# A change to a kernel

A Trainium2 kernel in Tile. Each change is traced through the code before it is run; then its result is given, and at the end why.

## The inputs

From the reference program:

~~~python
D_MODEL = 2048
BATCH = 1
SEQ = 256
DEPTH = 2
N_EVEN = (DEPTH + 1) // 2
N_ODD = DEPTH // 2
SSD_WIDTH = D_MODEL
SSD_HEAD_DIM = 64
SSD_HEADS = SSD_WIDTH // SSD_HEAD_DIM
SSD_GROUPS = 4
SSD_STATE = 128
SSD_CONV = 4
SSD_CHUNK = 256
SSD_CONV_DIM = SSD_WIDTH + 2 * SSD_GROUPS * SSD_STATE
ATT_HEADS = 16
ATT_HEAD_DIM = 128
ATT_WIDTH = ATT_HEADS * ATT_HEAD_DIM
MOBA_BLOCK = 256
MOBA_TOPK = 3
MOBA_Q_CHUNK = 64
ROPE_THETA = 500000.0
ROPE_DIM = ATT_HEAD_DIM // 4
_Z_END = SSD_WIDTH
_XBC_END = _Z_END + SSD_CONV_DIM
_DT_END = _XBC_END + SSD_HEADS
_Q_END = _DT_END + ATT_WIDTH
_K_END = _Q_END + ATT_WIDTH
_V_END = _K_END + ATT_WIDTH
IN0_WIDTH = _V_END + ATT_WIDTH
SPLITS0 = (_Z_END, _XBC_END, _DT_END, _Q_END, _K_END, _V_END)
MIX0_WIDTH = SSD_WIDTH + ATT_WIDTH
S5_WIDTH = D_MODEL
S5_GROUP = 16
S5_GROUPS = S5_WIDTH // S5_GROUP
S5_STATE = 64
S5_SCAN_CHUNK = 128
S5_C_STD = 0.5
DEEPNORM_ALPHA = (2 * DEPTH) ** 0.25
DEEPNORM_BETA = (8 * DEPTH) ** -0.25
~~~

The reference program's inputs, by name, type and shape:

~~~text
x: float32 [1, 256, 2048]
in0_w: float32 [1, 2048, 13344]
conv_w: float32 [1, 4, 3072]
conv_b: float32 [1, 3072]
dt_bias: float32 [1, 32]
a_log: float32 [1, 32]
ssd_d: float32 [1, 32]
ssd_norm_g: float32 [1, 2048]
out0_w: float32 [1, 4096, 2048]
in1_w: float32 [1, 2048, 4096]
s5_lam_re: float32 [1, 128, 64]
s5_lam_im: float32 [1, 128, 64]
s5_log_dt: float32 [1, 128]
s5_b_re: float32 [1, 128, 64, 16]
s5_b_im: float32 [1, 128, 64, 16]
s5_c_re: float32 [1, 128, 16, 64]
s5_c_im: float32 [1, 128, 16, 64]
s5_d: float32 [1, 2048]
glu_w: float32 [1, 2048, 4096]
out1_w: float32 [1, 2048, 2048]
ln_g: float32 [2, 2048]
ln_b: float32 [2, 2048]
~~~

## The kernel

This version passes the check below. Parts that the changes do not touch are left out, as marked.

~~~python
import math
from collections import deque
from contextlib import ExitStack
import numpy as np
import concourse.bass as bass
from concourse import mybir
F32 = mybir.dt.float32
F32R = mybir.dt.float32r
AF = mybir.ActivationFunctionType
OP = mybir.AluOpType
PSUM = bass.MemoryType.PSUM
DRAM = bass.MemoryType.DRAM
P = 128
S = 256
D = 2048
KT = D // P
UK = 2
CU = KT // UK
# ... lines 19 to 25 stand in the diff
MAGIC = 12582912.0
PI_C1 = 6.28125
PI_C2 = float(np.float16(2 * math.pi - PI_C1))
PI_C3 = 2 * math.pi - PI_C1 - PI_C2
PI_LIM = 3.1415925
SLOT = np.array([[8 * (q // 4) + 4 * (q % 2) + 2 * ((q // 2 % 2) ^ h) + q // 2 % 2 for q in range(64)] for h in range(2)])
GORDER = [16 * h + p + 8 * i for h in range(8) for p in range(8) for i in range(2)]
class Pair(list):
    def __init__(self, both, parts):
        super().__init__(parts)
        self.both = both
CONST = {}
PARAM = {}
def _fields(table, spec):
    at = 0
# ... lines 41 to 44 left out
NCONST = _fields(CONST, [("ident", 128), ("causal", 256), ("tril", 128), ("shift", 384),
# ... lines 46 to 48 left out
def _constants():
# ... lines 50 to 54 left out
    put("ident", np.eye(P, dtype=np.float32))
# ... lines 56 to 70 left out
    cos, sin = np.cos(ang).astype(np.float32).T, np.sin(ang).astype(np.float32).T
# ... lines 72 to 75 left out
def _chunk(w):
    k, n = w.shape
    return w.reshape(k // (UK * P), UK, P, n // 512, 512).transpose(3, 0, 2, 1, 4).reshape(-1, P, UK * 512)
def _layout(inp):
# ... lines 80 to 83 left out
    a["xt"] = np.ascontiguousarray(x.T.reshape(KT, P, S).transpose(1, 0, 2))
# ... lines 85 to 90 left out
    a["wdt"] = np.ascontiguousarray(dt.reshape(KT, P, 32).transpose(1, 0, 2))
# ... lines 92 to 97 left out
    tail = list(range(16, 32)) + list(range(16))
    a["wo0"] = np.concatenate([_chunk(w[tail if c == 3 else order, :, 512 * c : 512 * c + 512].reshape(4096, 512)) for c in range(4)], 0)
# ... lines 100 to 102 left out
    first = [0, 1, 2, 3, 4, 5, 8, 9, 10, 11, 12, 13, 6, 7, 14, 15]
    w = _chunk(w.reshape(D, 4096))
    a["wglu"] = np.concatenate([w[first], w[16:]], 0)
# ... lines 106 to 112 left out
    put("convw", f["conv_w"][0].T.reshape(24, P, 4)[ft].transpose(1, 0, 2))
    put("convb", f["conv_b"][0].reshape(24, P)[ft].T)
    put("normg", f["ssd_norm_g"][0].reshape(16, P).T)
    put("ln0g", f["ln_g"][0].reshape(16, P).T)
    put("ln0b", f["ln_b"][0].reshape(16, P).T)
# ... lines 118 to 120 left out
    def two(m):
        m = np.broadcast_to(m, (128, 64))[GORDER]
        dup = np.concatenate([m.T, m.T], 0)
# ... lines 124 to 128 left out
    put("s5d", np.broadcast_to(d, (64, 2, 16, 4)).reshape(64, P).T)
# ... lines 130 to 138 left out
def trunk(tc, io, out):
    nc = tc.nc
    V, A, G, T = nc.vector, nc.scalar, nc.gpsimd, nc.tensor
# ... lines 142 to 145 left out
    with ExitStack() as top:
        enter = top.enter_context
        cst = enter(tc.tile_pool(name="cst", bufs=1))
        slot = enter(tc.tile_pool(name="slot", bufs=1))
        st = enter(tc.tile_pool(name="st", bufs=4))
# ... lines 151 to 153 left out
        pt = cst.tile([P, NPARAM], F32, name="params")
        def C(name):
            lo, hi = CONST[name]
            return ct[:, lo:hi]
        def PR(name):
            lo, hi = PARAM[name]
            return pt[:, lo:hi]
        ident = C("ident")
        def aux():
            return auxp.tile([P, 512], F32, tag="aux", name=nm("aux"))
        def big(tag, shape, dt=F32):
            return slot.tile(shape, dt, tag=tag, name=nm(tag))
        units = []
        for name in ("wi0", "wo0", "wi1", "wglu", "wo1"):
            units += [io[name][i] for i in range(io[name].shape[0])]
        ready = {}
        nsplit = [0]
        early = {}
        last = {}
        keep = [None, range(0)]
        def split_to(i):
            while nsplit[0] <= min(i, len(units) - 1):
                n = nsplit[0]
                if n in early:
                    early.pop(n)()
                raw = st.tile([P, UK, 512], F32, tag="raw", name=nm("raw"))
                if n == 0:
                    wh = st.tile([P, UK, 512], F32R, tag="wh", name=nm("wh"))
                    wl = st.tile([P, UK, 512], F32R, tag="wl", name=nm("wl"))
                    for k in range(UK):
                        xpart(k)
                        nc.sync.dma_start(raw[:, k, :], units[n][:, k * 512 : k * 512 + 512])
                        A.activation(wh[:, k, :], raw[:, k, :], AF.Copy)
                        V.tensor_tensor(wl[:, k, :], raw[:, k, :], wh[:, k, :].bitcast(F32), op=OP.subtract)
                    ready[n] = (wh, wl)
                    nsplit[0] += 1
                    continue
                nc.sync.dma_start(raw.rearrange("p k n -> p (k n)"), units[n])
                pool, th, tl = (keep[0], f"wh{n % 8}", f"wl{n % 8}") if n in keep[1] else (st, "wh", "wl")
                wh = pool.tile([P, UK, 512], F32R, tag=th, name=nm("wh"))
                last["a"] = A.activation(wh, raw, AF.Copy)
                wl = pool.tile([P, UK, 512], F32R, tag=tl, name=nm("wl"))
                last["v"] = V.tensor_tensor(wl, raw, wh.bitcast(F32), op=OP.subtract)
                ready[n] = (wh, wl)
                nsplit[0] += 1
        jobs = deque()
        back = deque()
# ... lines 201 to 221 stand in the diff
            both = main.tile([P, 2, 512], F32, tag=f"m{turnno[0] % 2}", name=nm("main"))
            return Pair(both, [both[:, o, :] for o in range(2)])
        def xmm(ps, o, wpair, j, hk, start, stop):
            (xh, xl), k = hk
            wh, wl = wpair
# ... lines 227 to 247 stand in the diff
                    prelude(u)
# ... lines 249 to 255 stand in the diff
                    for j, o in steps:
                        xmm(ps, o, wpair, j, hl(u * UK + j), u == 0 and j == 0, last and j == UK - 1)
                unit[0] += 1
                pump(nu - 1 - u)
            return ps
        def product_pair(hl, between, after):
            pss = [banks(), banks()]
            for lo, hi in ((0, CU - 2), (CU - 2, CU)):
                for n, ps in enumerate(pss):
                    for u in range(lo, hi):
                        split_to(unit[0] + 3)
                        wpair = ready.pop(unit[0])
                        for j in range(UK):
                            for o in range(2):
                                xmm(ps, o, wpair, j, hl(u * UK + j), u == 0 and j == 0, u == CU - 1 and j == UK - 1)
                        unit[0] += 1
                        pump(hi - 1 - u)
                    if hi == CU:
# ... lines 274 to 280 stand in the diff
                wpair = ready.pop(unit[0])
                for j in range(UK):
                    for o in range(2):
                        xmm(ps, o, wpair, j, hl(u * UK + j), u == 0 and j == 0, False)
                unit[0] += 1
                pump(nu - nk - 1 - u)
            drain()
            base = unit[0]
            for o in range(2):
# ... lines 290 to 297 stand in the diff
                    drain()
            for i in range(nk):
                ready.pop(base + i)
# ... lines 301 to 307 stand in the diff
            px = aux()
            for i in range(n):
                T.matmul(px[:64, 0:64], idle, idle, start=i == 0, stop=i == n - 1)
        xh = big("A", [P, KT, S], F32R)
        xl = big("B", [P, KT, S], F32R)
        wb = [dram.tile([P, 1792], F32, name=f"wb{b}") for b in range(16)]
        rho = cst.tile([P, 64], F32, name="rho")
        mr0 = cst.tile([P, 2, 4], F32, name="mr0")
        mr1 = cst.tile([P, 2, 4], F32, name="mr1")
        st0 = cst.tile([P, 2, 4, 6], F32, name="st0")
        st1 = cst.tile([P, 2, 4, 6], F32, name="st1")
        ax = enter(ExitStack())
        auxp = ax.enter_context(tc.tile_pool(name="auxp", bufs=4, space=PSUM))
        with ExitStack() as l0:
            wk = l0.enter_context(tc.tile_pool(name="wk", bufs=1))
            pp = l0.enter_context(tc.tile_pool(name="pp", bufs=1))
# ... lines 324 to 329 left out
            def xpiece(i):
                def go():
                    xr = a4([P, UK, S])
                    nc.sync.dma_start(xr, io["xt"][:, UK * i : UK * i + UK, :])
                    ks = slice(UK * i, UK * i + UK)
                    A.activation(xh[:, ks, :], xr, AF.Copy)
                    V.tensor_tensor(xl[:, ks, :], xr, xh[:, ks, :].bitcast(F32), op=OP.subtract)
# ... lines 337 to 340 left out
            for i in range(1, CU):
                early[i] = xpiece(i)
            def xpart(k):
                xr = a4([P, S])
                nc.sync.dma_start(xr, io["xt"][:, k, :])
                A.activation(xh[:, k, :], xr, AF.Copy)
                V.tensor_tensor(xl[:, k, :], xr, xh[:, k, :].bitcast(F32), op=OP.subtract)
            warm(WARM0)
            def xhl(k):
                return (xh, xl), k
            hdt = {}
            def dt_mm():
                wdt = a4([P, KT, 32])
                nc.sync.dma_start(wdt, io["wdt"])
                wdp = wk.tile([P, KT, 64], F32R, tag="a4", bufs=6, name="wdp")
                A.activation(wdp[:, :, 0:32], wdt, AF.Copy)
                V.tensor_tensor(wdp[:, :, 32:64], wdt, wdp[:, :, 0:32].bitcast(F32), op=OP.subtract)
                pdt = hdt["p"] = aux()[:64, :S]
                for k in range(KT):
                    T.matmul(pdt, wdp[:, k, :], xh[:, k, :], start=k == 0, stop=False, skip_group_check=True)
                    T.matmul(pdt[:32], wdp[:, k, 0:32], xl[:, k, :], start=False, stop=k == KT - 1, skip_group_check=True)
# ... lines 362 to 366 left out
            def dt_jobs():
                h = {}
                def soft1():
                    A.activation(sel, C("sel"), AF.Copy)
# ... lines 371 to 375 left out
                    A.activation(na, hdt["p"][32:64, :], AF.Copy)
                    V.scalar_tensor_tensor(sx, hdt["p"][0:32, :], PR("dtb")[:32, :], na, op0=OP.add, op1=OP.add)
                    V.scalar_tensor_tensor(na, sx, -1.0, sx, op0=OP.mult, op1=OP.min)
                    A.activation(e, na, AF.Exp)
                    V.tensor_scalar(r, e, 2.0, None, op0=OP.add)
                    V.reciprocal(r, r)
                def soft2():
# ... lines 383 to 387 left out
                    for k in range(7, 4, -1):
                        G.tensor_scalar(pl, pl, 1.0 / (2 * k + 1), None, op0=OP.add)
                        G.tensor_tensor(pl, pl, w2, op=OP.mult)
                def soft3():
                    u, w2, pl, dtv = h["e"]
                    for k in range(4, -1, -1):
                        G.tensor_scalar(pl, pl, 1.0 / (2 * k + 1), None, op0=OP.add)
                        G.tensor_tensor(pl, pl, w2 if k else u, op=OP.mult)
                def soft4():
# ... lines 397 to 399 left out
                    V.scalar_tensor_tensor(dtv, pl, 2.0, sx, op0=OP.mult, op1=OP.add)
# ... lines 401 to 404 left out
                    V.tensor_tensor_scan(r, e, na, 0.0, op0=OP.mult, op1=OP.add)
                    A.activation(cumhl[0:32, :], r, AF.Copy)
                    V.tensor_tensor(cumhl[32:64, :], r, cumhl[0:32, :].bitcast(F32), op=OP.subtract)
                def turn():
# ... lines 409 to 411 left out
                    for t in range(2):
                        T.transpose(px[:, t * 32 : t * 32 + 32], dtv[:, t * P : t * P + P], ident[:32, :32])
                        T.transpose(px[:, 64 + t * 32 : 96 + t * 32], r[:, t * P : t * P + P], ident[:32, :32])
                    A.activation(dts.rearrange("p t h -> p (t h)"), px[:, 0:64], AF.Copy)
                    A.activation(cums.rearrange("p t h -> p (t h)"), px[:, 64:128], AF.Copy)
# ... lines 417 to 419 left out
            def conv_jobs(ps, ft, dst):
                acc = a4([P, 4, S])
                def tap(f):
                    def go():
                        src = ps[f // 2][:, (f % 2) * S : (f % 2) * S + S]
                        A.activation(acc[:, f, :], src, AF.Identity, bias=cb[:, ft + f : ft + f + 1], scale=cw[:, ft + f, 3:4])
                        for k in (2, 1, 0):
                            sh = 3 - k
                            V.scalar_tensor_tensor(acc[:, f, sh:], src[:, : S - sh], cw[:, ft + f, k : k + 1], acc[:, f, sh:],
                                                   op0=OP.mult, op1=OP.add)
                    return go
                jobs.extend([tap(f) for f in range(4)])
                jobs.append(lambda: A.activation(dst, acc, AF.Silu))
            bT = a4([P, 4, S])
            cT = a4([P, 4, S])
            ps = product("w", xhl)
            conv_jobs(ps, 0, bT)
            jobs.append(dt_mm)
            jobs.extend(dt_jobs())
            ps = product("w", xhl)
            conv_jobs(ps, 4, cT)
            fmem = big("F", [P, 4096])
# ... lines 442 to 444 left out
            def cb_job(g):
                def go():
                    px = aux()
                    T.matmul(px[:, 0:256], bT[:, g, 0:P], cT[:, g, :], start=True, stop=True)
                    T.matmul(px[:, 256:384], bT[:, g, P:S], cT[:, g, P:S], start=True, stop=True)
                    V.tensor_tensor(cbm[:, g, 0:128], px[:, 0:128], C("tril"), op=OP.mult)
                    A.activation(cbm[:, g, 128:256], px[:, 128:256], AF.Copy)
                    V.tensor_tensor(cbm[:, g, 256:384], px[:, 256:384], C("tril"), op=OP.mult)
                return go
            for g in range(4):
                jobs.append(cb_job(g))
# ... lines 456 to 462 left out
            sgn = C("sgn")[:, 0:1]
            nsg = C("sgn")[:, 1:2]
            def trig_job():
# ... lines 466 to 475 left out
                V.tensor_scalar(kk, th, 1.0 / (2 * math.pi), MAGIC, op0=OP.mult, op1=OP.add)
                V.tensor_scalar(kk, kk, MAGIC, None, op0=OP.subtract)
                for cc in (PI_C1, PI_C2, PI_C3):
                    V.scalar_tensor_tensor(th, kk, -cc, th, op0=OP.mult, op1=OP.add)
# ... lines 480 to 484 left out
                V.tensor_scalar(co, sh, -1.0, 1.0, op0=OP.mult, op1=OP.add)
# ... lines 486 to 490 left out
            def table_job():
# ... lines 492 to 494 left out
                V.scalar_tensor_tensor(em, ex, 1.0, em, op0=OP.add, op1=OP.mult)
                V.tensor_tensor(em, em, co, op=OP.mult)
                V.tensor_tensor(em, em, sh, op=OP.subtract)
# ... lines 498 to 502 left out
                V.tensor_tensor(t0, t0, th, op=OP.add)
# ... lines 504 to 507 left out
                V.tensor_tensor(wr, wr, th, op=OP.add)
# ... lines 509 to 511 left out
                V.tensor_tensor(wi, wi, th, op=OP.subtract)
# ... lines 513 to 515 left out
                for w, n, top in ((lam, 128, 3), (lap, 64, 4)):
                    tp, tq = t0[:, 0:n], th[:, 0:n]
                    for k, a, b in ((1, 0, 0), (2, 1, 0), (3, 1, 1)):
# ... lines 519 to 524 left out
                        V.tensor_tensor(w[:, 0, :, k], tp, tq, op=OP.subtract)
                        V.tensor_tensor(tp, ar, bi, op=OP.mult)
                        V.tensor_tensor(tq, ai, br, op=OP.mult)
                        V.tensor_tensor(w[:, 1, :, k], tp, tq, op=OP.add)
            def phasor_job(k):
                def go():
                    sl = slice(8 * k, 8 * k + 8)
                    G.memset(cs[:, 0, :, 0:1], 1.0)
                    G.memset(cs[:, 1, :, 0:1], 0.0)
                    for i in range(2):
                        G.tensor_copy(cs[:, i, :, 1], phi[:, i, sl])
                    n = 1
                    while n < 64:
# ... lines 538 to 541 left out
                        G.tensor_tensor(cs[:, 0, :, n + 1 : n + 1 + m], pq[:, 0, 0, :, 0:m], pq[:, 1, 1, :, 0:m], op=OP.subtract)
                        G.tensor_tensor(cs[:, 1, :, n + 1 : n + 1 + m], pq[:, 0, 1, :, 0:m], pq[:, 1, 0, :, 0:m], op=OP.add)
# ... lines 544 to 549 left out
            def block_jobs(b):
                h = {}
                gs = slice(8 * b, 8 * b + 8)
                def bars():
# ... lines 554 to 564 left out
                    V.tensor_tensor(bb[:, 0], bb[:, 0], tv[:, 0], op=OP.add)
                    V.tensor_tensor(bb[:, 1], bb[:, 1], tv[:, 1], op=OP.subtract)
# ... lines 567 to 588 left out
                def pes():
# ... lines 590 to 599 left out
                    A.activation(ob[:, 0:512], pe, AF.Copy)
# ... lines 601 to 604 left out
                    V.tensor_tensor(kt, C("kmask").unsqueeze(1).to_broadcast([P, 4, 16]), dc, op=OP.mult)
                    V.tensor_tensor(kt, pk[:, 0:64].rearrange("p (a m) -> p a m", m=16), kt, op=OP.add)
                    nc.gpsimd.dma_start(wb[b][:, 0:1024], ob)
                def mts():
# ... lines 609 to 611 left out
                    for j in range(3):
                        T.matmul(pm[:, j * 128 : j * 128 + 128], C("shift")[:, j * P : j * P + P], kf, start=True, stop=True)
                    mv = om.rearrange("p (k t) -> p t k", t=4)
                    V.tensor_copy(mv[:, 3, :], kf)
                    for j in range(3):
                        A.activation(mv[:, 2 - j, :], pm[:, j * 128 : j * 128 + 128], AF.Copy)
# ... lines 618 to 620 left out
            jobs.extend([trig_job, table_job])
            xs = big("C", [P, 2, D])
            held = deque()
            def xs_jobs(ps, j):
                xT = a4([P, 4, S])
                conv_jobs(ps, 8 + 4 * j, xT)
                def back(t):
                    def go():
                        px = aux()
                        transpose4(px, [xT[:, f, t * P : t * P + P] for f in range(4)])
                        A.activation(xs[:, t, 512 * j : 512 * j + 512], px, AF.Copy)
                    return go
                while held:
                    jobs.append(held.popleft())
                held.extend([back(0), back(1)])
            for j in range(4):
                ps = product("w", xhl)
                xs_jobs(ps, j)
                jobs.extend([phasor_job(2 * j), phasor_job(2 * j + 1)])
            sz = big("D", [P, KT, S])
# ... lines 641 to 644 left out
            def head_jobs(k):
# ... lines 646 to 648 left out
                def bcast():
                    d["px"] = aux()
                    for i, h in heads:
                        T.matmul(d["px"][:, i * 256 : i * 256 + 256], sel[:, h : h + 1].to_broadcast([P, P]), cumhl, start=True, stop=True)
# ... lines 653 to 659 left out
                def weigh():
                    df = d["df"]
                    for i, h in heads:
# ... lines 663 to 667 left out
                        V.scalar_tensor_tensor(dg, ident.unsqueeze(1).to_broadcast([P, 2, P]), PR("ssdd")[:, h : h + 1], dg,
                                               op0=OP.mult, op1=OP.add)
                def apply():
# ... lines 671 to 675 left out
                    for i, h in heads:
                        xc = slice(64 * h, 64 * h + 64)
                        yo = yp[64 * i : 64 * i + 64, :]
                        T.matmul(yo, xs[:, 0, xc], df[:, i, 0:256], start=True, stop=False)
                        T.matmul(yo[:, 128:256], xs[:, 1, xc], df[:, i, 256:384], start=False, stop=True)
                def comb():
                    if k % 2 == 1:
# ... lines 683 to 686 left out
                        for f in range(2):
                            G.tensor_tensor(ssq, ssq, jk[:, f, :], op=OP.add)
                return [bcast, decay, weigh, apply, comb]
            pairy = [None]
            def skewed(lists):
                n = max(len(x) for x in lists)
                out = []
                for t in range(len(lists) + n - 1):
                    fs = [lists[t - s][s] for s in range(n - 1, -1, -1) if 0 <= t - s < len(lists) and s < len(lists[t - s])]
                    out.append(lambda fs=fs: [f() for f in fs])
                return out
            def rms_job():
                px = aux()[:, 0:S]
                T.matmul(px, ones, ssq, start=True, stop=True)
                V.tensor_scalar(ssq, px, 1.0 / D, EPS, op0=OP.mult, op1=OP.add)
# ... lines 702 to 708 left out
            for j in range(4):
                ps = product("w", xhl)
                for i in range(2):
                    fs = slice(4 * j + 2 * i, 4 * j + 2 * i + 2)
                    jobs.append(lambda ps=ps, i=i, fs=fs: A.activation(sz[:, fs, :].rearrange("p f n -> p (f n)"), ps[i], AF.Silu))
                if j == 0:
                    jobs.extend(held)
                    goal[0] = unit[0] + 6 * CU
                    back.extend(skewed([head_jobs(k) for k in range(16)]))
            yb = {}
            cosb = C("rope")[0:64].unsqueeze(1).to_broadcast([64, 2, S])
            sinb = C("rope")[64:128].unsqueeze(1).to_broadcast([64, 2, S])
            def rope_jobs(ps, dst):
                def rot(i):
                    def go():
                        pv = ps[i].rearrange("p (f n) -> p f n", n=S)
                        q = dst[:, 2 * i : 2 * i + 2, :]
                        tm = b3([64, 2, S])
                        A.activation(q[64:128], pv[64:128], AF.Copy)
                        V.tensor_tensor(q[0:64], pv[0:64], cosb, op=OP.mult)
                        V.tensor_tensor(tm[0:32], pv[32:64], sinb[32:64], op=OP.mult)
                        V.tensor_tensor(tm[32:64], pv[0:32], sinb[0:32], op=OP.mult)
                        G.tensor_tensor(q[0:64], q[0:64], tm, op=OP.add)
                    return go
                jobs.extend([rot(0), rot(1)])
            def attn_jobs(g, qT, kT, v, sg):
                for hp in range(2):
                    hold = {}
                    def score(i, hp=hp, hold=hold):
                        def go():
# ... lines 739 to 745 left out
                            T.matmul(px[:, 0:128], qT[:, h, 0:P], kT[:, h, 0:P], start=True, stop=True)
                            T.matmul(px[:, 128:384], qT[:, h, P:S], kT[:, h, :], start=True, stop=True)
                            m0, m1 = mx[:, 2 * i : 2 * i + 1], mx[:, 2 * i + 1 : 2 * i + 2]
                            V.tensor_tensor_reduce(out=sn[:, i, 0:128], in0=px[:, 0:128], in1=C("causal")[:, 128:256], scale=-SCALE,
                                                   scalar=-NEG, op0=OP.add, op1=OP.min, accum_out=m0)
                            V.tensor_tensor_reduce(out=sn[:, i, 128:384], in0=px[:, 128:384], in1=C("causal"), scale=-SCALE,
                                                   scalar=-NEG, op0=OP.add, op1=OP.min, accum_out=m1)
# ... lines 753 to 756 left out
                    def turn(i, hp=hp, hold=hold):
                        def go():
# ... lines 759 to 767 left out
                            A.activation(hold["pT"][:, i, :], px[:, 0:384], AF.Copy)
                        return go
                    def pv(hp=hp, hold=hold):
                        pT = hold["pT"]
                        px = aux()
                        for i in range(2):
                            h = 2 * hp + i
                            hs = slice(h * P, h * P + P)
                            po = px[:, i * S : i * S + S]
                            T.matmul(po, v[:, 0, hs], pT[:, i, 0:256], start=True, stop=False)
                            T.matmul(po[:, 128:256], v[:, 1, hs], pT[:, i, 256:384], start=False, stop=True)
                        if not yb:
                            yb["h"] = big("C", [P, KT, S], F32R)
                            yb["l"] = big("F", [P, KT, S], F32R)
# ... lines 782 to 785 left out
                        A.activation(ybh[:, f : f + 2, :], sv, AF.Copy)
                        V.tensor_tensor(ybl[:, f : f + 2, :], sv, ybh[:, f : f + 2, :].bitcast(F32), op=OP.subtract)
                    jobs.extend([score(0), score(1), turn(0), turn(1), pv])
            for g in range(4):
                ps = product("w", xhl)
                qT = a4([P, 4, S])
                rope_jobs(ps, qT)
                ps = product("w", xhl)
                kT = a4([P, 4, S])
                rope_jobs(ps, kT)
                ps = product("x", xhl)
                v = a4([P, 2, 512])
                jobs.extend([lambda ps=ps, v=v, t=t: A.activation(v[:, t, :], ps[t], AF.Copy) for t in range(2)])
                if g == 0:
                    finish()
                    back.append(rms_job)
                    back.extend([scale_job(2 * f) for f in range(8)])
                    for b in range(16):
                        back.extend(block_jobs(b))
                    goal[0] = unit[0] + 13 * CU + 6 * CU
                ps = product("w", xhl)
                sg = a4([P, 4, S])
                jobs.extend([lambda ps=ps, sg=sg, i=i: A.activation(sg[:, 2 * i : 2 * i + 2, :].rearrange("p f n -> p (f n)"), ps[i], AF.Silu)
                             for i in range(2)])
                attn_jobs(g, qT, kT, v, sg)
            yah = big("A", [P, KT, S], F32R)
            yal = big("B", [P, KT, S], F32R)
            def ya_job(i):
                def go():
                    fs = slice(4 * i, 4 * i + 4)
                    A.activation(yah[:, fs, :], sz[:, fs, :], AF.Copy)
                    V.tensor_tensor(yal[:, fs, :], sz[:, fs, :], yah[:, fs, :].bitcast(F32), op=OP.subtract)
                return go
            for i in range(4):
                jobs.insert(3 * i, ya_job(i))
# ... lines 821 to 826 left out
            def tailhl(k):
                return ((yb["h"], yb["l"]), k) if k < 16 else ((yah, yal), k - 16)
            x1 = {}
            def res0(xr, ps, j, ts):
                t0, t1 = ts[0], ts[-1] + 1
                nc.sync.dma_start(xr[:, t0:t1, :], io["xn"][j][:, t0:t1, :])
                for t in ts:
                    dst = x1[0][:, t, 512 * j : 512 * j + 512]
                    V.scalar_tensor_tensor(dst, xr[:, t, :], ALPHA, ps[t], op0=OP.mult, op1=OP.add)
                    V.bn_stats(st0[:, t, j, :], dst)
            ps = product("x", mixhl, 2 * CU, prelude=lambda u: drain() if u == 4 else None)
            x1[0] = big("D", [P, 2, D])
            jobs.append(lambda ps=ps: res0(a4([P, 2, 512]), ps, 0, (0, 1)))
            for j in range(1, 3):
                ps = product("x", mixhl, 2 * CU)
                if j < 2:
                    jobs.append(lambda ps=ps, j=j: res0(a4([P, 2, 512]), ps, j, (0, 1)))
            drain()
            finish()
        def lnrow(i):
            return io["lnr"][i : i + 1, :].to_broadcast([P, D])
        def norm_stats(stt, mr, t):
            V.bn_aggr(mr[:, t, 0:2], stt[:, t, :, :].rearrange("p a b -> p (a b)"))
            V.tensor_scalar(mr[:, t, 2:3], mr[:, t, 1:2], EPS, None, op0=OP.add)
            A.activation(mr[:, t, 2:3], mr[:, t, 2:3], AF.Sqrt)
            return lambda: V.reciprocal(mr[:, t, 2:3], mr[:, t, 2:3])
        with ExitStack() as lt:
            tp = lt.enter_context(tc.tile_pool(name="tp", bufs=1))
            keep[0], keep[1] = tp, range(unit[0] + 2 * CU - NKEEP, unit[0] + 2 * CU)
            rows = [tp.tile([P, D], F32, name=f"row{i}") for i in range(2)]
            for i in range(2):
                nc.sync.dma_start(rows[i], lnrow(i))
            jobs.append(lambda ps=ps: res0(tp.tile([P, 2, 512], F32, tag="xr", name="xr2"), ps, 2, (0, 1)))
# ... lines 860 to 870 stand in the diff
                        pin.enter_context(tc.issue_after(tail["v"].ins))
# ... lines 872 to 907 stand in the diff
            sp = l1.enter_context(tc.tile_pool(name="sp", bufs=1, space=PSUM))
            def w1(tag, shape, bufs=2, dt=F32):
                return wk.tile(shape, dt, tag=tag, bufs=bufs, name=nm(tag))
            ud = [dram.tile([32, 64, 64], F32, name=f"ud{j}") for j in range(4)]
            yd = [dram.tile([32, 64, 64], F32, name=f"yd{j}") for j in range(4)]
            y5 = {}
            def u_store(ps, j):
                ut = w1("ut", [P, 4, S], 1)
                for i in range(2):
                    A.activation(ut[:, 2 * i : 2 * i + 2, :].rearrange("p f n -> p (f n)"), ps[i], AF.Copy)
                nc.gpsimd.dma_start(ud[j].rearrange("g a c -> (g a c)").rearrange("(f p t) -> p f t", p=P, t=S), ut)
            um = {}
            def u_load(hh):
                j, h = hh // 2, hh % 2
# ... lines 922 to 927 left out
            steps = {}
            def at(t, f):
                steps.setdefault(t, []).append(f)
            ysd = {}
            def ssm(b):
# ... lines 933 to 945 left out
                def enc():
                    px = d["x"] = sp.tile([P, 2, 512], F32, tag="enc", name=nm("enc"))
                    wt, u = d["w"], um[b // 2]
                    for q in range(2):
                        for r in range(2):
                            for e, i, at in tiles:
                                a = 2 * q + e
                                T.matmul(px[64 * at : 64 * at + 64, i, r * 128 + q * 64 : r * 128 + q * 64 + 64],
                                         wt[64 * i : 64 * i + 64, a * P + 64 * r : a * P + 64 * r + 64],
                                         u[64 * i : 64 * i + 64, 4 * b2 + a, :], start=True, stop=True)
                def turned(src):
                    p1, p2 = w1("p1", [P, 2, 256]), w1("p2", [P, 2, 256])
                    for p, t in ((p1, d["cos"]), (p2, d["sin"])):
                        if src is None:
                            t4 = t.rearrange("p r (i n) -> p r i n", i=2)
                            sv = d["x"][:, :, 0:256].rearrange("p i (r n) -> p r i n", r=2)
                            V.tensor_tensor(p.rearrange("p r (i n) -> p r i n", i=2), sv, t4, op=OP.mult)
                        else:
                            V.tensor_tensor(p, src, t, op=OP.mult)
                    return p1, p2
                def rec1():
                    p1, p2 = turned(None)
                    V.tensor_tensor(p1[:, 0], p1[:, 0], p2[:, 1], op=OP.add)
                    V.tensor_tensor(p1[:, 1], p1[:, 1], p2[:, 0], op=OP.subtract)
                    d["p"] = p1
                def rec2():
                    rt = d["rt"].rearrange("p a c -> p (a c)")
                    gt = d["g"] = w1("gt", [P, 2, 256])
                    for r in range(2):
                        V.tensor_tensor_scan(gt[:, r, :], rt, d["p"][:, r, :], 0.0, op0=OP.mult, op1=OP.add)
                    p1, p2 = turned(gt)
                    V.tensor_tensor(gt[:, 0], p1[:, 0], p2[:, 1], op=OP.subtract)
                    V.scalar_tensor_tensor(gt[:, 1], p1[:, 1], -1.0, p2[:, 0], op0=OP.mult, op1=OP.subtract)
                def dec():
                    wt, u, gt = d["w"], um[b // 2], d["g"]
                    py = d["y"] = sp.tile([P, 2, 512], F32, tag="dec", name=nm("dec"))
                    for q in range(2):
                        for part in range(3):
                            for e, i, at in tiles:
                                a = 2 * q + e
                                rows = slice(64 * at, 64 * at + 64)
                                o = py[64 * e : 64 * e + 64, at, q * 64 : q * 64 + 64]
                                if part == 0:
                                    rhs = u[rows, 8 + 2 * b2 + q, :] if e else u[rows, 4 * b2 + a, :]
                                    T.matmul(o, wt[rows, 1024 + 64 * a : 1088 + 64 * a], rhs, start=True, stop=False)
                                else:
                                    k = 512 + 256 * (part - 1) + 64 * (2 * i + q)
                                    n = 64 * (2 * i + q)
                                    T.matmul(o[:, 1:64], wt[rows, k : k + 64], gt[rows, part - 1, n : n + 63], start=False, stop=part == 2)
                def act():
# ... lines 996 to 1000 left out
                    if b2 == 1:
                        dst = yd[j][16 * h : 16 * h + 16].rearrange("(i q e) a c -> e a i q c", i=2, e=2)
                        for i in range(2):
                            nc.gpsimd.dma_start(dst[0, :, i], ys[0:64, i])
                            nc.gpsimd.dma_start(dst[1, :, 1 - i], ys[64:128, i])
                t = 2 * b
                at(t + 4, act)
                at(t + 3, dec)
                at(t + 2, rec2)
                at(t + 1, rec1)
                at(t, enc)
                at(t - 1, table)
                at(t - 2, load)
            def y_load(j):
                y5[j] = w1("ut", [P, 4, S], 1)
                nc.gpsimd.dma_start(y5[j], yd[j].rearrange("g a c -> (g a c)").rearrange("(f p t) -> p f t", p=P, t=S))
            def y_split(j):
                if j == 0:
                    y5["h"] = big("A", [P, KT, S], F32R)
# ... lines 1020 to 1028 stand in the diff
                    at(2 * b - 2, lambda b=b: u_load(b // 2))
                if b % 4 == 3:
                    at(2 * b + 6, lambda b=b: y_load(b // 4))
                    at(2 * b + 8, lambda b=b: y_split(b // 4))
            sg1 = wk.tile([P, 2, D], F32, tag="sg1", bufs=1, name="sg1")
            for j in range(8):
                ps = product("w" if j < 4 else "x", x1hl) if j else first1
                if j < 4:
                    jobs.append(lambda ps=ps, j=j: u_store(ps, j))
                else:
                    jobs.append(lambda ps=ps, j=j: A.activation(sg1[:, :, 512 * j - 2048 : 512 * j - 1536], ps.both, AF.Silu))
                if j == 0:
                    back.extend([lambda fs=fs: [f() for f in fs] for t, fs in sorted(steps.items())])
                    goal[0] = unit[0] + 7*CU+10
            def y5hl(k):
                return (y5["h"], y5["l"]), k
            y2h = big("C", [P, KT, S], F32R)
            y2l = big("F", [P, KT, S], F32R)
            def glu_jobs(ps, j):
# ... lines 1048 to 1054 left out
                def turn():
                    px = sp.tile([P, 2, 512], F32, tag=("enc", "dec")[j % 2], name=nm("turn"))[:, 0, :]
                    transpose4(px, [d["t"][:, o, f * P : f * P + P] for f in range(2) for o in range(2)])
                    pv = px.rearrange("p (f s c) -> p f s c", f=2, s=4)
                    ho, lo = (y[:, 2 * j : 2 * j + 2, :].rearrange("p f (c s) -> p f s c", s=4) for y in (y2h, y2l))
                    A.activation(ho, pv, AF.Copy)
                    V.tensor_tensor(lo, pv, ho.bitcast(F32), op=OP.subtract)
                rest = lambda: None
                jobs.extend([gate, rest, rest, turn])
# ... lines 1064 to 1066 left out
            for j in range(2, 8):
                ps = product("x", y5hl)
                glu_jobs(ps, j)
            first2 = product("x", y2hl)
        with ExitStack() as l2:
            tp = l2.enter_context(tc.tile_pool(name="tp2", bufs=1))
            keep[0], keep[1] = tp, range(unit[0] + 2 * CU, unit[0] + 3 * CU)
            gb1 = big("A", [P, 2, D])
            nc.gpsimd.dma_start(gb1[:, 0, :], lnrow(2))
            nc.gpsimd.dma_start(gb1[:, 1, :], lnrow(3))
            def res1(ps, j, t):
                dst = x1[:, t, 512 * j : 512 * j + 512]
                V.scalar_tensor_tensor(dst, dst, ALPHA, ps[t], op0=OP.mult, op1=OP.add)
                V.bn_stats(st1[:, t, j, :], dst)
            for j in range(3):
                ps = product("x", y2hl, prelude=lambda u: split_to(unit[0] + 3 + u) if j == 2 else None) if j else first2
                for t in range(2):
                    jobs.append(lambda ps=ps, j=j, t=t: res1(ps, j, t))
            def after1(ps, t):
                def first():
                    res1(ps, 3, t)
                    norm_stats(st1, mr1, t)()
                    V.scalar_tensor_tensor(mr1[:, t, 3:4], mr1[:, t, 0:1], -1.0, mr1[:, t, 2:3], op0=OP.mult, op1=OP.mult)
                def piece(i):
                    def go():
                        sl = slice(576 * i, min(576 * i + 576, D))
                        xv = x1[:, t, sl]
                        if i == 3:
                            A.activation(xv, xv, AF.Identity, bias=mr1[:, t, 3:4], scale=mr1[:, t, 2:3])
                            G.tensor_tensor(xv, xv, gb1[:, 0, sl], op=OP.mult)
                            G.tensor_tensor(xv, xv, gb1[:, 1, sl], op=OP.add)
                        else:
                            V.scalar_tensor_tensor(xv, xv, mr1[:, t, 0:1], gb1[:, 0, sl], op0=OP.subtract, op1=OP.mult)
                            V.scalar_tensor_tensor(xv, xv, mr1[:, t, 2:3], gb1[:, 1, sl], op0=OP.mult, op1=OP.add)
                        (nc.sync if i % 2 else nc.scalar).dma_start(out[t * P : t * P + P, sl], xv)
                    return go
                jobs.append(first)
                jobs.extend([piece(i) for i in (3, 0, 1, 2)])
            product_apart(y2hl, CU, CU, after1)
            drain()
def kernel(**inputs):
# ... lines 1108 to 1112 left out
    for name, a in _layout(inputs).items():
        arrays[f"in_{name}"] = np.ascontiguousarray(a)
        io[name] = nc.dram_tensor(f"in_{name}", a.shape, mybir.dt.from_np(a.dtype), kind="ExternalInput").ap()
    out = nc.dram_tensor("out_x", (S, D), F32, kind="ExternalOutput").ap()
# ... lines 1117 to 1120 left out
~~~

## The check

Each version is built for the chip and then run in the instruction-level simulator with its race detector on. The run must end, and the outputs must be finite and agree with the reference within bounds. A version can fail by a data race, a semaphore race, a deadlock, NaN or inf, wrong values, a read of memory that it has not written, or a refusal by the build. The simulator fills memory that was never written with NaN and refuses most reads of bytes that still belong to an earlier tile. Tile gives a tile its slot at its first write; tiles of one tag take their slots in the order in which the code first writes them, while other ready work may be reordered; a deadlock over slots is found when the kernel is built.

## Change 1, to the kernel above

~~~diff
--- before.py
+++ after.py
@@ -19,7 +19,8 @@
 ALPHA = 4.0 ** 0.25
 NKEEP = 6
 WARM0 = 70
-WARM1 = 60
+WARM1 = 30
+WARM2 = 4
 EPS = 1e-5
 NEG = -1e30
 SCALE = 128.0 ** -0.5
@@ -201,21 +202,26 @@
         goal = [0, 0.0]
         unit = [0]
         turnno = [0]
+        def run(job):
+            with ExitStack() as pin:
+                for ins in last.values():
+                    pin.enter_context(tc.issue_after(ins.ins))
+                job()
         def pump(left):
             n = -(-len(jobs) // max(left, 1))
             for _ in range(n):
-                jobs.popleft()()
+                run(jobs.popleft())
             if back:
                 goal[1] += len(back) / max(goal[0] - unit[0], 1)
             while back and goal[1] >= 1.0:
-                back.popleft()()
+                run(back.popleft())
                 goal[1] -= 1.0
         def drain():
             while jobs:
-                jobs.popleft()()
+                run(jobs.popleft())
         def finish():
             while back:
-                back.popleft()()
+                run(back.popleft())
             goal[1] = 0.0
         def banks():
             turnno[0] += 1
@@ -227,21 +233,25 @@
             sl = slice(o * P, o * P + P)
             for i, (l, r) in enumerate(((xh, wh), (xh, wl), (xl, wh))):
                 T.matmul(ps[o], l[:, k, sl], r[:, j, :], start=start and i == 0, stop=stop and i == 2)
-        def wmm(ps, u, nu, hl, wpair):
+        def wmm(ps, u, nu, hl, wpair, late=None):
             pv = [p.rearrange("p (f n) -> p f n", n=S) for p in ps]
             wh, wl = wpair
             steps = [(j, o) for j in range(UK) for o in range(4)]
             if u == nu - 1:
                 steps = [(j, o) for o in range(4) for j in range(UK)]
-            for j, o in steps:
-                first, end = u == 0 and j == 0, u == nu - 1 and j == UK - 1
-                (xh, xl), k = hl(u * UK + j)
-                sl = slice(o * P, o * P + P)
-                for i, (l, r) in enumerate(((wh, xh), (wh, xl), (wl, xh))):
-                    T.matmul(pv[o // 2][:, o % 2, :], l[:, j, sl], r[:, k, :],
-                             start=first and i == 0 and o % 2 == 0, stop=end and i == 2 and o % 2 == 1,
-                             skip_group_check=True)
-        def product(kind, hl, nu=CU, prelude=None):
+            for terms in ((0, 2), (1,)) if late else ((0, 1, 2),):
+                if late and terms == (1,):
+                    late()
+                for j, o in steps:
+                    first, end = u == 0 and j == 0, u == nu - 1 and j == UK - 1
+                    (xh, xl), k = hl(u * UK + j)
+                    sl = slice(o * P, o * P + P)
+                    for i in terms:
+                        l, r = ((wh, xh), (wh, xl), (wl, xh))[i]
+                        T.matmul(pv[o // 2][:, o % 2, :], l[:, j, sl], r[:, k, :],
+                                 start=first and i == 0 and o % 2 == 0, stop=end and i == 2 and o % 2 == 1,
+                                 skip_group_check=True)
+        def product(kind, hl, nu=CU, prelude=None, late=None):
             ps = banks()
             for u in range(nu):
                 if prelude:
@@ -249,7 +259,7 @@
                 split_to(unit[0] + 3)
                 wpair = ready.pop(unit[0])
                 if kind == "w":
-                    wmm(ps, u, nu, hl, wpair)
+                    wmm(ps, u, nu, hl, wpair, late if u == 0 else None)
                 else:
                     last = u == nu - 1
                     steps = [(j, o) for o in range(2) for j in range(UK)] if last else [(j, o) for j in range(UK) for o in range(2)]
@@ -274,7 +284,7 @@
                         after(ps, n)
                 if lo == 0:
                     between()
-        def product_apart(hl, nu, nk, after):
+        def product_apart(hl, nu, nk, after, mid=None):
             ps = banks()
             for u in range(nu - nk):
                 split_to(unit[0] + 3 + u)
@@ -290,8 +300,11 @@
                 for i in range(nk):
                     split_to(base + i + 3)
                     u = nu - nk + i
-                    for j in range(UK):
-                        xmm(ps, o, ready[base + i], j, hl(u * UK + j), u == 0 and j == 0, u == nu - 1 and j == UK - 1)
+                    with ExitStack() as pin:
+                        if mid and o == 1 and i == nk - 1:
+                            pin.enter_context(tc.issue_after(mid().ins))
+                        for j in range(UK):
+                            xmm(ps, o, ready[base + i], j, hl(u * UK + j), u == 0 and j == 0, u == nu - 1 and j == UK - 1)
                     pump(nk - 1 - i)
                 after(ps, o)
                 if o == 0:
@@ -301,7 +314,8 @@
             unit[0] += nk
         def transpose4(dst, srcs):
             for i, s in enumerate(srcs):
-                T.transpose(dst[:, i * P : i * P + P], s, ident)
+                end = T.transpose(dst[:, i * P : i * P + P], s, ident)
+            return end
         idle = cst.tile([P, 64], F32R, name="idle")
         G.memset(idle.bitcast(F32), 0.0)
         def warm(n):
@@ -860,11 +874,8 @@
             x1n = x1[0]
             x1t = {}
             tail = {}
-            def step(t, i, stats=None):
-                if not x1t:
-                    x1t["h"] = big("C", [P, KT, S], F32R)
-                    x1t["l"] = big("F", [P, KT, S], F32R)
-                sl = slice(512 * i, 512 * i + 512)
+            def scaled(t, f0, nf, stats=None):
+                sl = slice(P * f0, P * (f0 + nf))
                 xv = x1n[:, t, sl]
                 with ExitStack() as pin:
                     if tail:
@@ -872,36 +883,50 @@
                     V.scalar_tensor_tensor(xv, xv, mr0[:, t, 0:1], rows[0][:, sl], op0=OP.subtract, op1=OP.mult)
                     if stats:
                         stats()
-                    op2 = V.scalar_tensor_tensor(xv, xv, mr0[:, t, 2:3], rows[1][:, sl], op0=OP.mult, op1=OP.add)
-                tail["v"] = op2
+                    tail["v"] = V.scalar_tensor_tensor(xv, xv, mr0[:, t, 2:3], rows[1][:, sl], op0=OP.mult, op1=OP.add)
+            def turned(t, f0, nf):
+                if not x1t:
+                    x1t["h"] = big("C", [P, KT, S], F32R)
+                    x1t["l"] = big("F", [P, KT, S], F32R)
                 px = aux()
-                transpose4(px, [x1n[:, t, (4 * i + f) * P : (4 * i + f) * P + P] for f in range(4)])
-                pv = px.rearrange("p (f c s) -> p f s c", f=4, s=4)
-                fs = slice(4 * i, 4 * i + 4)
-                hv = x1t["h"][:, fs, :].rearrange("p f (s c) -> p f s c", s=4)[:, :, :, 32 * t : 32 * t + 32]
-                lv = x1t["l"][:, fs, :].rearrange("p f (s c) -> p f s c", s=4)[:, :, :, 32 * t : 32 * t + 32]
+                end = transpose4(px, [x1n[:, t, f * P : f * P + P] for f in range(f0, f0 + nf)])
+                pv = px[:, 0 : nf * P].rearrange("p (f c s) -> p f s c", f=nf, s=4)
+                hv, lv = (x1t[n][:, f0 : f0 + nf, :].rearrange("p f (s c) -> p f s c", s=4)[:, :, :, 32 * t : 32 * t + 32] for n in "hl")
                 A.activation(hv, pv, AF.Copy)
-                low = V.tensor_tensor(lv, pv, hv.bitcast(F32), op=OP.subtract)
-                if (t, i) in ((0, 1), (1, 0)):
-                    tail["v"] = low
+                with ExitStack() as pin:
+                    if tail:
+                        pin.enter_context(tc.issue_after(tail["v"].ins))
+                    low = V.tensor_tensor(lv, pv, hv.bitcast(F32), op=OP.subtract)
+                return end, low
+            def step(t, i):
+                scaled(t, 4 * i, 4)
+                turned(t, 4 * i, 4)
             def after0(ps, t):
                 def first():
                     with ExitStack() as pin:
                         if tail:
                             pin.enter_context(tc.issue_after(tail["v"].ins))
                         res0(tp.tile([P, 2, 512], F32, tag="xr", name=nm("xr")), ps, 3, (t,))
-                    step(t, 0, norm_stats(st0, mr0, t))
+                    scaled(t, 0, 2 if t else 4, norm_stats(st0, mr0, t))
                 jobs.append(first)
-                if t == 0:
-                    jobs.append(lambda: step(0, 1))
-            product_apart(tailhl, 2 * CU, NKEEP, after0)
+                jobs.append((lambda: scaled(1, 2, 2)) if t else (lambda: scaled(0, 4, 4)))
+            def mid():
+                turned(0, 0, 4)
+                end, tail["v"] = turned(0, 4, 4)
+                return end
+            product_apart(tailhl, 2 * CU, NKEEP, after0, mid)
+            drain()
             warm(WARM1)
-            drain()
+            end, tail["v"] = turned(1, 0, 2)
+            with tc.issue_after(end.ins):
+                warm(WARM2)
             x1 = x1n
+            def rest0():
+                tail["v"] = turned(1, 2, 2)[1]
             def x1hl(k):
                 return (x1t["h"], x1t["l"]), k
             later = {1: [(1, 1)], 3: [(0, 2), (1, 2)], 5: [(0, 3), (1, 3)]}
-            first1 = product("w", x1hl, prelude=lambda u: [step(t, i) for t, i in later.get(u, [])])
+            first1 = product("w", x1hl, prelude=lambda u: [step(t, i) for t, i in later.get(u, [])], late=rest0)
         ax.close()
         with ExitStack() as l1:
             wk = l1.enter_context(tc.tile_pool(name="wk1", bufs=2))
@@ -1020,9 +1045,8 @@
                     y5["l"] = big("B", [P, KT, S], F32R)
                 yt = y5[j]
                 fs = slice(4 * j, 4 * j + 4)
-                with tc.issue_after(last["a"].ins), tc.issue_after(last["v"].ins):
-                    A.activation(y5["h"][:, fs, :], yt, AF.Copy)
-                    V.tensor_tensor(y5["l"][:, fs, :], yt, y5["h"][:, fs, :].bitcast(F32), op=OP.subtract)
+                A.activation(y5["h"][:, fs, :], yt, AF.Copy)
+                V.tensor_tensor(y5["l"][:, fs, :], yt, y5["h"][:, fs, :].bitcast(F32), op=OP.subtract)
             for b in range(16):
                 ssm(b)
                 if b % 2 == 0:
~~~

### Trace

1. The diff, in its order.
 - Constants: `WARM1` goes from 60 to 30, and `WARM2 = 4` is new.
 - `run(job)`: every popped job now runs inside `tc.issue_after` on `last["a"]` and `last["v"]`.
 - `wmm`/`product`: `late` splits the terms of unit 0 into (0, 2), then (1,).
 - `product_apart`: `mid` is called at `o == 1`, `i == nk - 1`, and pins the last unit's matmuls.
 - `transpose4` returns its last transpose.
 - `step` becomes `scaled` plus `turned`. `after0` only scales; `mid`, the code after `drain()` and `rest0` do the turning. Tags C and F, `aux` banks, `x1n` and `mr0` are touched.
 - `y_split` loses its own two pins.

2. `run`. `last` is the dict of `trunk`; the boolean `last = u == nu - 1` is local to `product` and does not reach `run`. At unit 0 the `n == 0` branch sets no entry, which is harmless. For later units the edges go from job work on ScalarE to the last `A.activation(wh, raw, ...)`, and from job work on VectorE to the last `wl` subtract. Both were traced earlier, so every edge points backwards in code order.

3. Can such an edge close a cycle over slots? A split of unit n needs a `raw` slot (freed by an earlier split) and a `wh`/`wl` slot of 4. At `split_to(unit[0] + 3)` the live units are unit..unit+3, so the slot belonged to unit-1, whose matmuls are already traced. Those matmuls need a `m0`/`m1` bank pair, freed by jobs of the product two back. `pump(nu - 1 - u)` ends with left 0, hence `max(left, 1)` = 1, and empties `jobs` by the last unit. A cycle would need a job tile whose slot is freed only by later-traced work. Printed lists put older stages first: `skewed` takes s from n-1 down to 0, and `steps` holds block b-1's later stages ahead of block b's. The definition of `a4` is left out. The printed lines give no cycle.

4. The removed pins in `y_split`. It is reached by `at(2 * b + 8, ...)`, whose lists enter `back`, popped only by `run(back.popleft())` in `pump` and `finish`. The same two edges are therefore applied by `run`, at the job's start. No split is traced within the job, so `last` is the same. Closed.

5. `wmm` with `late`. Only unit 0 passes it (`late if u == 0 else None`). With terms (0, 2): j=0, o=0, i=0 has `start` true and clears the bank. Then i=2 adds. At o=1, i=0 has `start` false and overwrites on clear bits, since the Trainium skill's PSUM page says a matmul without `first_mm` overwrites where the bit is clear. o=2 and o=3 do the same in the second bank. The (1,) pass then has i=1, never a start, and adds. `stop` needs u = nu - 1 = 7, so it is untouched. All three terms are issued once per (j, o): 8 × 3 = 24 matmuls. Without `late`, the tuple `((0, 1, 2),)` gives the old order.

6. Are scaled columns in place before `mid` turns them? `after0(ps, 0)` appends `first` (res0, `scaled(0, 0, 4)`, columns 0:512) and `scaled(0, 4, 4)` (512:1024). After o=0, `drain()` runs them. `mid` comes in the o=1 pass at i=5, reading `x1n[:, 0, 0:1024]`: written. `tail["v"]` exists from the first `scaled`, so `turned`'s `if tail` pin is well defined.
 `norm_stats` is still evaluated as an argument before the first multiply and its reciprocal runs between the two, as `stats()`. `st0` for j=0..2 was filled by earlier jobs, j=3 by `res0` in `first`.

7. Slots C and F at `mid`. They held `yb["h"]` and `yb["l"]`, read by `tailhl` for k < 16, i.e. u = 0..7 of 16. The kept units are u = 10..15, k = 20..31, reading `yah`/`yal` in A and B. So all readers of the old C and F are traced before the new first write in `A.activation(hv, pv, AF.Copy)`. Does the pinned matmul loop back? Unit 15's matmuls at o=1 wait for the second `transpose4`, which needs scaled x1n of t=0 (VectorE work from ps[0]) and two `aux` banks. The first evacuation needs C and F, freed by units already issued. No dependence on ps[1] being finished, hence no cycle.

8. PSUM. `main` uses two tags of two banks, `aux` four: eight banks in all. The transposes land in `aux` banks, so the open group in ps[1] keeps its bits. `warm` tiles are further `aux` tiles, written only by TensorE. `idle` lives in `cst`, zeroed by `G.memset`, so the WARM2 matmuls read written data; their edge to `end.ins` is backwards.

9. The t=1 side. `after0(ps, 1)` gives `scaled(1, 0, 2)` (0:256) and `scaled(1, 2, 2)` (256:512). The new `drain()` runs both before `turned(1, 0, 2)` in code, which transposes f = 0, 1. With nf=2, `px[:, 0:256]` is viewed as (f=2, c=32, s=4), and the target is `[P, 2, 4, 32]` at columns 32:64 of c: shapes agree. With nf=4 the view equals the old one.

10. Is every f of `x1t` filled before being read? Unit 0 reads k=0, 1: t=0 from `mid`, t=1 from `turned(1, 0, 2)`. `rest0`, inside unit 0, fills f=2, 3 of t=1; unit 1 reads k=2, 3 after that. The prelude at u=1 runs `step(1, 1)`, f 4..7, and t=0's were in `mid`; unit 2 reads k=4, 5. At u=3 f 8..11 arrive for unit 4, at u=5 f 12..15 for unit 6. Nothing is read unwritten, and nothing is scaled twice: t=0 pieces 0, 1, 2, 3 and t=1 halves, 1, 2, 3 each occur once.

11. Names and operands. `end` is assigned locally in `wmm`, `transpose4`, `turned` and `mid`; the trunk-level `end` is used at once. The `turned(src)` in `ssm` is local. The subtract reads one PSUM input (`pv`) and one from SBUF, which is legal for VectorE. `.ins` is taken from a transpose's return, while the passing code took it only from ScalarE and VectorE results; nothing printed says it differs.

12. Weighing: no printed line gives a fault. The riskiest new access is unit 1's read of f=2, 3 at t=1, closed by `late()` in unit 0 calling `rest0`. The remaining doubt is the wide pinning in `run` against pools whose sizes are left out. The forecast is that it passes.

Verdict before the run: it passes the check (chance of passing: 86 in 100).

### Result

The version deadlocked.

~~~text
DeadlockException: Deadlock detected!
Tile xr_1259_9668 (needed by I-9669, InstDMACopy from kernel.py::846) is waiting for a slot of tag 'xr' of pool 'tp' (bufs=1); all of that tag's slots are held by xr_1254_9604.
Tile wh_1249_9546 (needed by I-9547, InstActivation from kernel.py::195) is waiting for a slot of tag 'wh' of pool 'st' (bufs=4); all of that tag's slots are held by wh_1237_9498, wh_1240_9504, wh_1243_9522, wh_1246_9528.
Tile raw_1276_9904 (needed by I-9905, InstDMACopy from kernel.py::192) is waiting for a slot of tag 'raw' of pool 'st' (bufs=4); all of that tag's slots are held by raw_1248_9544, raw_1251_9550, raw_1268_9826, raw_1271_9856.
If the tiles on a line above must be live at the same time, raise bufs= for their tag or give some of them another tag.
  line 1141, in kernel: with _tile.TileContext(nc, schedule_with_timeline_sim=True) as tc:
~~~

## Trying a fix

The fault is the wait of `run` on `last`. In `product_apart`, `split_to(unit[0] + 3 + u)` reaches 21 at u = 9, counted from the product's first unit. Units 10 to 15 are kept in `tp`; 16 to 21 need six `wh` slots of `st`, which has four. Units 16 to 19 hold wh_1237, 1240, 1243 and 1246; wh_1249 is unit 20 and waits for the matmuls of unit 16, in `first1`. `last` names unit 21. The job with xr_1254 is therefore pinned behind unit 21's subtract, never releases `xr` to xr_1259, and never scales the data which `first1` reads. That is a cycle; step 3 took unit + 3 as the furthest split. A repair must pin only to splits whose slots traced matmuls free. Choosing the split in `run` covers every caller and keeps the prefetch.

~~~diff
--- before.py
+++ after.py
@@ -172,4 +172,5 @@
         early = {}
         last = {}
+        behind = {}
         keep = [None, range(0)]
         def split_to(i):
@@ -196,4 +197,5 @@
                 wl = pool.tile([P, UK, 512], F32R, tag=tl, name=nm("wl"))
                 last["v"] = V.tensor_tensor(wl, raw, wh.bitcast(F32), op=OP.subtract)
+                behind[n] = list(last.values())
                 ready[n] = (wh, wl)
                 nsplit[0] += 1
@@ -205,5 +207,5 @@
         def run(job):
             with ExitStack() as pin:
-                for ins in last.values():
+                for ins in behind.get(min(nsplit[0] - 1, unit[0] + 3), ()):
                     pin.enter_context(tc.issue_after(ins.ins))
                 job()
~~~

Jobs now wait for a split no further than `unit[0] + 3`. Its `st` slot comes from unit - 1 or earlier, already traced; during the kept passes it is unit 13, held in `tp`. The drain after `product_apart` pins to unit 19, which has a slot. Ordinary products keep their pins, since their splits are no further than `unit[0] + 3` when `pump` runs a job. No tile is added. Remaining risks are a cycle in left-out job code or a fault in the new `mid` order that the deadlock hid. Chance of passing: 85 in 100.

The patched version passed the check.

The run confirms that the deadlock is gone with `mid`, `late` and `WARM2` kept; the patched version was not run on a chip. The patch cures the fault for the check. It gives up the pin to the newest split where the lead passes unit + 3. "A repair must pin only" is too strong: a pin to a split whose slot is freed by later-traced matmuls is harmless if neither those matmuls nor what they wait for needs the pinned work.

## Why change 1 failed

The rule comes from the code: a pin backwards in code order is safe only if its target can issue without the pinned work. Tiles of one tag take their slots in code order, so the newest split waits behind every earlier one of its tag. Before the change the jobs around `product_apart` carried no split pin, so their work could issue while the splits far ahead still waited for slots.

On a chip. The build stops while the instructions are being ordered, so no program exists and nothing reaches a chip.

The trace in hindsight. Step 3 went wrong: "At `split_to(unit[0] + 3)` the live units are unit..unit+3". That is the call in `product`, but `product_apart` prints `split_to(unit[0] + 3 + u)`, which runs twelve units ahead of unit[0] at u = 9. Its claim that the matmuls which free the slot are already traced therefore fails there. Its line "A cycle would need a job tile whose slot is freed only by later-traced work" is false too: the tile that waits for later-traced work is the split's own `wh`, to which the job is only pinned. So its conclusion "The printed lines give no cycle" is false as well.

Step 2 rightly noted that every edge points backwards in code order, but that is no safeguard when the target waits for a slot freed by later code. Step 7 searched for a loop through the pinned matmuls and the slots of C, F and `aux`, and did not ask which split `last` held when `first` ran. Its conclusion "hence no cycle" is false: the VectorE work from ps[0] is pinned behind unit 21's subtract, which waits for the matmuls of unit 16, and those read what that work scales. Counting 22 split units, less 10 consumed and 6 kept, against 4 `wh` slots would have shown it. Step 12's "no printed line gives a fault" is false, and it rested its doubt on pool sizes left out, while `st` is printed with `bufs=4`.

To carry over. When a change pins work behind the most recent prefetch, find how far ahead the prefetch loop has run at each such point, and check that the pinned target does not wait for a slot that only a consumer of the pinned work will free.
